# A change to a kernel

A Trainium2 kernel in raw Bass. Each change is traced through the code before it is run; then its result is given, and at the end why.

## The inputs

From the reference program:

~~~python
D_MODEL = 1024
BATCH = 1
SEQ = 512
DEPTH = 1
D_MIX = D_MODEL
GLA_HEADS = 4
GLA_DV = D_MIX // 2 // GLA_HEADS
GLA_DK = GLA_DV // 2
GLA_LOWRANK = 16
GLA_TAU = 16.0
GLA_CHUNK = 64
SWA_HEADS = 8
SWA_KV_HEADS = 2
SWA_HD = (D_MIX - GLA_HEADS * GLA_DV) // SWA_HEADS
SWA_WINDOW = 128
D_FF = 2816
CONV_K = 3
EPS = 1e-6
GLA_Q = GLA_HEADS * GLA_DK
GLA_K = GLA_HEADS * GLA_DK
GLA_V = GLA_HEADS * GLA_DV
GLA_R = GLA_HEADS * GLA_DV
SWA_Q = SWA_HEADS * SWA_HD
SWA_K = SWA_KV_HEADS * SWA_HD
SWA_V = SWA_KV_HEADS * SWA_HD
SPLITS = (GLA_Q, GLA_K, GLA_V, GLA_R, GLA_LOWRANK, SWA_Q, SWA_K, SWA_V)
P_IN = sum(SPLITS)
DEPTH_2 = 2
HEAD_DIM = 64
FOX_HEADS = 8
NSA_HEADS = 8
NSA_KV_GROUPS = 2
NSA_GROUP_SIZE = NSA_HEADS // NSA_KV_GROUPS
CMP_BLOCK = 32
CMP_STRIDE = 16
SLC_BLOCK = 64
N_SELECT = 16
WINDOW = 512
Q_BLOCK = 128
POOL_WINDOWS = (2, 4, 8, 16)
POOL_GROUP = D_MODEL // len(POOL_WINDOWS)
FFN_HIDDEN = -(-8 * D_MODEL // (3 * 256)) * 256
RMS_EPS = 1e-6
BIG = 1e30
def setup_inputs(seed=0):
    out = dict(first_inputs(seed))
    for name, value in second_inputs(seed + 1).items():
        if name != "x":
            out[name + "_2"] = value
    return out
def setup_inputs(seed=0):
    import zlib
    import numpy as np
    out = dict(_drawn_inputs(seed))
    spreads = {}
    factors = {'b_alpha': 2.935,
     'gla_norm': 5.276,
     'q_norm': 8.0,
     'k_norm': 8.0,
     'sinks': 33.816,
     'ffn_norm': 3.578,
     'conv_b': 3.412,
     'nsa_cmp_pe_2': 6.157,
     'pool_scale_2': 3.695}
    for name, (base, spread) in spreads.items():
        noise = np.random.default_rng([zlib.crc32(name.encode()), seed]).standard_normal(out[name].shape)
        drawn = base * np.exp(spread * noise) if base else spread * noise
        out[name] = __import__('jax').numpy.asarray(drawn.astype(out[name].dtype))
    for name, factor in factors.items():
        out[name] = (out[name] * factor).astype(out[name].dtype)
    return out
~~~

## The kernel

This version passes the check below. Parts that the changes do not touch are left out, as marked.

~~~python
import numpy as np
import concourse.bass as bass
from concourse import mybir
from contextlib import ExitStack
P = 128
S = 512
D = 1024
KD = D // P
FF = 2816
KF = FF // P
WU = 8
EPS = 1e-6
HD = 64
CHUNK = 64
NCH = S // CHUNK
NB = S // P
NCMP = 31
BIG = 1e33
NHEADS = 8
SLOPE = [2.0 ** -(h + 1) for h in range(NHEADS)]
NPOOL, MAXW = 4, 16
GW = D // NPOOL
RAW, SPL = 4, 2
PHASES = [("in_a", 19), ("out_a", 8), ("up_a", 44), ("down_a", 22), ("in_b", 23), ("out_b", 8),
          ("up_b0", 44), ("down_b0", 22), ("pool", 2), ("up_b1", 44), ("down_b1", 22)]
FIRST, COUNT, ORDER = {}, {}, [p[0] for p in PHASES]
_n = 0
for _name, _c in PHASES:
    FIRST[_name], COUNT[_name] = _n, _c
    _n += _c
DOWN_END = {(KF * (m + 1) - 1) // WU: m for m in range(KD)}
DOWN_INNER = [m for m in range(KD) if KF * (m + 1) % WU]
DOWN_BASE = {"down_a": 0, "down_b0": len(DOWN_INNER), "down_b1": 2 * len(DOWN_INNER)}
FLOW = [("norm", 0), ("gemm", "in_a"), ("mix_a", 0), ("gemm", "out_a"), ("norm", 1), ("gemm", "up_a"),
        ("gemm", "down_a"), ("norm", 2), ("gemm", "in_b"), ("mix_b", 0), ("gemm", "out_b"), ("post", 3),
        ("norm", 4), ("gemm", "up_b0"), ("gemm", "down_b0"), ("post", 5), ("norm", 6), ("gemm", "pool"),
        ("post", 7), ("norm", 8), ("gemm", "up_b1"), ("gemm", "down_b1"), ("post", 9)]
GAIN = {0: "mix_norm", 1: "ffn_norm", 2: "g00", 3: "g01", 4: "g02", 5: "g03", 6: "g10", 7: "g11",
        8: "g12", 9: "g13"}
STREAMED = {1: "out_a", 2: "down_a", 3: "out_b", 5: "down_b0", 7: "pool", 9: "down_b1"}
BOUNDARY = [0, 4, 6, 8]
APPLIED = [0, 1, 2, 4, 6, 8]
POSTS = [3, 5, 7, 9]
XMODE = ("out_a", "down_a")
VEC = {}
# ... lines 46 to 51 left out
NVEC = _c
def build(nc, xT, vecs, conv, sinks, w_alpha2, pe, cmp_w1, cmp_w2, weights, yT, flow=FLOW):
    f32, f32r, bf16 = mybir.dt.float32, mybir.dt.float32r, mybir.dt.bfloat16
    ALU, ACT, AX = mybir.AluOpType, mybir.ActivationFunctionType, mybir.AxisListType
# ... lines 56 to 59 left out
    with ctx:
        def sb(name, shape, dt=f32, where=ctx):
            return where.enter_context(nc.sbuf_tensor(name, shape, dt))
        def sem(name):
            return ctx.enter_context(nc.semaphore(name))
# ... lines 65 to 70 left out
        rstd = sb("rstd", [P, S])
# ... lines 72 to 149 left out
        ps = ctx.enter_context(nc.psum_tensor("ps", [P, 8, S], f32))
        raw_ready = [sem(f"raw_ready{i}") for i in range(RAW)]
        hi_done, lo_done, unit_done = sem("hi_done"), sem("lo_done"), sem("unit_done")
        down_done = sem("down_done")
        evac = {p: sem(f"evac_{p}") for p in names}
# ... lines 155 to 157 left out
        hid = {k: sem("hidden_" + k) for k in ("tap2", "tap1", "tap0", "silu", "prod", "ahi", "alo")}
# ... lines 159 to 166 left out
        A = {k: sem("a_" + k) for k in (
# ... lines 168 to 171 left out
        B = {}
        if has_b:
            B = {k: sem("b_" + k) for k in (
# ... lines 175 to 178 left out
        BANK_MS = 4
        LN_EXP = "natural_log_exp_and_others"
        RSTD_OF = {"in_a": 0, "up_a": 1, "in_b": 2, "up_b0": 4, "pool": 6, "up_b1": 8}
        POOL_BANK, MEAN_BANK = [0, 2, 5, 0], [4, 7, 2, 3, 5, 6, 0, 1]
        if flow[-1][0] == "post":
            final_sem, final_count = x_done, 8 * (POSTS.index(flow[-1][1]) + 1)
        else:
            final_sem, final_count = evac[names[-1]], 8
        mix_unit = FIRST["in_b"]
        def units(eng, first, last, peel, step):
            for u in range(first, min(peel, last)):
                step(u, 0)
            first = max(first, peel)
            loops = (last - first) // 4
            if loops >= 2:
                with eng.Fori(0, loops) as i:
                    for u in range(first, first + 4):
                        step(u, i)
                first += 4 * loops
            for u in range(first, last):
                step(u, 0)
        def tile(buf, t):
            return buf[:, bass.ds(t * S, S)]
        def col(name, t=0):
            return vec[:, VEC[name] + t:VEC[name] + t + 1]
        def peel_of(p):
            return COUNT[p] if p[:4] == "down" else 4
        ITEMS_A = [(t, half, b) for t in range(4) for half in range(2) for b in range(NB)]
        ITEMS_B = [(br, t, half, b) for t in range(4) for half in range(2) for b in range(NB)
                   for br in ("slc", "win")]
        ITEMS_B += [("fox", t, half, b) for t in range(4) for half in range(2) for b in range(NB)]
        ZSQ, ZSK, ZSV, ZLR, ZGK, ZGQ, ZGV, ZGR = 0, 4, 5, 6, 7, 9, 11, 15
        ALONE = {"in_a": 6, "in_b": 11}
        LEAD = {"in_a": 20, "in_b": 16}
        LOOPED = {"in_a": 92, "in_b": 96}
        SPREAD = {"in_a": 34, "in_b": 86}
        NORMS_SWA = [4, 7, 10, 13, 16, 20]
        AFTER_SWA = [92, 100, 102, 104]
        BESIDE_B = [3, 2, 1, 0]
        def blocks_by(p, s):
            if p == "in_b":
                weight = [BESIDE_B[item[3]] for item in ITEMS_B[0:SPREAD[p]]]
                done = sum(weight[0:s + 1]) if s >= 0 else 0
                return LEAD[p] + (LOOPED[p] - LEAD[p]) * done // sum(weight)
            return min(LOOPED[p], LEAD[p] - (-(LOOPED[p] - LEAD[p]) * (s + 1) // SPREAD[p]))
        def finished_at(p, s):
            a = ALONE[p]
            return range(a + blocks_by(p, s - 1) // 8, a + blocks_by(p, s) // 8)
        GLA_LOGIT, GLA_KDT, GLA_SCORE, GLA_GVT = [0, 2], [9, 11], [13, 15, 17, 19], [21, 23, 25, 27]
        GLA_BANK = [4, 5, 7, 3]
        ZQ, ZKC, ZVC, ZKS, ZVS, ZKW, ZVW, ZFV, ZFQ, ZFK = 1, 5, 6, 7, 8, 9, 10, 11, 15, 19
        ZV = [ZVS, ZVW, ZFV, ZFV + 1, ZFV + 2, ZFV + 3]
        ZNC = [ZKC, ZVC, ZVS, ZVW, ZFV, ZFV + 1, ZFV + 2, ZFV + 3]
        GROUPS_B = [("nsa", t, half) for t in range(4) for half in range(2)] + [("fox", t, 0) for t in range(4)]
        NSA_KC, NSA_VC, NSA_CS, FOX_V = 1, [3, 5], [7, 9], [11, 13, 15, 17]
        NSA_CT, CT_HEADS = [18, 19, 22, 23, 26, 27, 30, 31], [0, 4, 1, 5, 2, 6, 3, 7]
        FOX_NC = [33 + 2 * h for h in range(NHEADS)]
        STORED = [(4 + t, ZQ + t) for t in range(4)] + [(t, ZFQ + t) for t in range(2)]
        SPLIT_AT = [88, 89, 89, 90, 90, 91]
        N_ITEMS_B = len(ITEMS_B)
        block = ctx.enter_context(nc.Block())
        @block.sync
        def _(sp):
            for p in names:
                n0 = FIRST[p]
                def load(u, i, p=p, n0=n0):
                    n = n0 + u
                    if n >= RAW:
                        sp.wait_ge(lo_done, n - RAW + 1 + 4 * i)
                    sp.dma_start(raw[n % RAW][:, :],
                                 weights[p][bass.ds(u + 4 * i, 1), :, :].rearrange("a p c -> (a p) c")
                                 ).then_inc(raw_ready[n % RAW], 16)
                    if n == 0:
                        for m in range(1, KD, 2):
                            sp.dma_start(x[:, m * S:m * S + S], xT[:, m * S:m * S + S]).then_inc(ld_x[m], 16)
                units(sp, 0, COUNT[p], 4, load)
            for m in range(KD):
                sp.wait_ge(final_sem, final_count - KD + m + 1)
                sp.dma_start(yT[:, m * S:m * S + S], x[:, m * S:m * S + S]).then_inc(stored, 16)
            sp.wait_ge(stored, 16 * KD)
        @block.gpsimd
        def _(pool):
            pool.dma_start(convw[:, :], conv).then_inc(ld_vec, 16)
# ... lines 262 to 264 left out
            def fill(ins):
                n_filled[0] += 1
                ins.then_inc(filled, 1)
                pool.wait_ge(filled, n_filled[0])
            def select(out, pattern, base, chan, op, value):
                return pool.affine_select(out=out, in_=out, compare_op=op, fill=value, base=base,
                                          pattern=pattern, channel_multiplier=chan)
# ... lines 272 to 292 left out
            if has_b:
                pool.wait_ge(unit_done, mix_unit + 1)
                for half in range(2):
                    rows = slice(HD * half, HD * half + HD)
# ... lines 297 to 313 left out
            if "pool" in names:
                pool.wait_ge(unit_done, FIRST["down_b0"] + COUNT["down_b0"])
                for g in range(NPOOL):
                    w = 2 << g
                    fill(pool.memset(band[:, 2 * g:2 * g + 2, :], 1.0 / w))
                    fill(pool.tensor_copy(band[:, 2 * g + 1, 0:w - 1], invc[:, 0:w - 1]))
                    pair = band[:, 2 * g:2 * g + 2, :]
                    fill(select(pair, [[0, 2], [-1, P]], w - 1, 1, ALU.is_ge, 0.0))
                    fill(pool.memset(spill[:, g, :], 1.0 / w))
                    fill(select(spill[:, g, :], [[-1, MAXW]], w - 1 - P, 1, ALU.is_ge, 0.0))
                fill(select(band[:, :, :], [[0, 2 * NPOOL], [1, P]], 0, -1, ALU.is_ge, 0.0))
                pool.tensor_tensor(band[:, :, :], band[:, :, :],
                                   ident[:, :].rearrange("p (a t) -> p a t", a=1).broadcast_to([P, 2 * NPOOL, P]),
                                   ALU.subtract).then_inc(B["band"], 1)
        @block.scalar
        def _(act):
            def split_hi(n, i):
                act.wait_ge(raw_ready[n % RAW], 16 * (n // RAW + 1 + i))
                if n >= SPL:
                    act.wait_ge(unit_done, n - SPL + 1 + 4 * i)
                act.activation(whi[n % SPL][:, :], raw[n % RAW][:, :], ACT.Copy).then_inc(hi_done, 1)
            def evacuate(p, u, i):
                n = FIRST[p] + u
                if p[:2] == "in":
                    return
                if p[:2] == "up":
                    if u % 2:
                        hidden(p, u, i)
                elif p[:4] == "down":
                    if u in DOWN_END:
                        m = DOWN_END[u]
                        if m in DOWN_INNER:
                            act.wait_ge(down_done, DOWN_BASE[p] + DOWN_INNER.index(m) + 1)
                        else:
                            act.wait_ge(unit_done, n + 1)
                        normalized(p, m, m % 4, None)
                elif p[:3] == "out":
                    act.wait_ge(unit_done, n + 1)
                    normalized(p, u, u % 4, None)
            def normalized(p, m, bank, scale):
                if p in XMODE:
                    act.wait_ge(evac[p], m + 1)
                if m >= 2:
                    act.wait_ge(sq_used, sq_base[p] + m - 1)
                src = tile(x, m) if p in XMODE else ps[:, bank, :]
                scale = 1.0 if scale is None else scale
                act.activation(sq[:, m % 2, :], src, ACT.Square, scale=scale).then_inc(sq_ready, 1)
                if p not in XMODE:
                    act.activation(tile(mt, m), ps[:, bank, :], ACT.Copy, scale=scale).then_inc(evac[p], 1)
                if p == "down_a":
                    act.activation(tile(hhi, m), tile(x, m), ACT.Copy, scale=col(GAIN[2], m)).then_inc(h_hi, 1)
            def hidden(p, u, i):
                k, f, fi = hid, u // 2, 2 * i
                done = pair_base[p] + f + fi
                if f >= 1 or p != "up_a":
                    act.wait_ge(k["prod"], done)
                if p == "up_a":
                    for s in range(2):
                        c = f + s * KF
                        act.wait_ge(evac[p], u + s + 4 * i)
                        act.activation(cvt[:, s, :], pre[:, s, :], ACT.Identity,
                                       bias=convw[:, bass.ds(3 * 2 * KF + c + fi, 1)],
                                       scale=convw[:, bass.ds(2 * 2 * KF + c + fi, 1)]).then_inc(k["tap2"], 1)
                    act.wait_ge(k["tap0"], 2 * f + 1 + 2 * fi)
                    act.activation(sil[:, :], cvt[:, 0, :], ACT.Silu).then_inc(k["silu"], 1)
                else:
                    act.wait_ge(evac[p], u + 4 * i)
                    act.activation(sil[:, :], pre[:, 0, :], ACT.Silu).then_inc(k["silu"], 1)
                act.wait_ge(k["prod"], done + 1)
                act.activation(tile(ahi, f + fi), gated[:, :], ACT.Copy).then_inc(k["ahi"], 1)
            def gemm(p):
                n0, count = FIRST[p], ALONE.get(p, COUNT[p])
                if p[:2] == "up":
                    act.preload_act_table(ACT.Silu)
                if p[:4] == "down":
                    act.preload_act_table_set(LN_EXP)
                def step(u, i):
                    split_hi(n0 + u, i)
                    evacuate(p, u - 2, i)
                units(act, 2, count, peel_of(p), step)
                for k in range(2):
                    evacuate(p, count - 2 + k, 0)
                    n = n0 + count + k
                    if n < n_units:
                        split_hi(n, 0)
            def beside(p, u):
                n = FIRST[p] + u + 2
                if n < n_units:
                    split_hi(n, 0)
            def statistics(e):
                act.wait_ge(ms_ready, e + 1)
                act.activation(rstd[:, :], ps[:, BANK_MS, :], ACT.Ln, bias=epsc[:, 0:1]).then_inc(rstd_ln, 1)
                act.wait_ge(rstd_ln, e + 1)
                act.activation(rstd[:, :], rstd[:, :], ACT.Exp, scale=-0.5).then_inc(rstd_ready, 1)
            def norm(e):
                for m in range(KD if e != 2 else 0):
# ... lines 410 to 423 left out
            def mix_a():
# ... lines 425 to 427 left out
                for j in range(6):
                    if j < 5:
                        act.wait_ge(evac[p], ZSQ + j + 1)
                        if j >= 2:
                            act.wait_ge(A["nms"], j - 1)
# ... lines 433 to 516 left out
                for t in range(4):
                    act.wait_ge(A["oc"], t + 1)
                    act.activation(tile(hhi, 4 + t), tile(za, ZSQ + t), ACT.Copy).then_inc(A["ohi"], 1)
                act.wait_ge(evac[p], COUNT[p])
                for h in range(4):
                    act.activation(tile(za, ZGR + h), tile(za, ZGR + h), ACT.Silu).then_inc(A["sig"], 1)
# ... lines 523 to 525 left out
            def mix_b():
# ... lines 527 to 545 left out
                act.preload_act_table(ACT.Gelu_apprx_tanh)
                act.wait_ge(B["hid"], 2)
                for kv in range(2):
                    act.activation(glu[:, 32 * kv:32 * kv + NCMP], ps[:, 3, 32 * kv:32 * kv + NCMP],
# ... lines 550 to 552 left out
                for s in range(N_ITEMS_B + 6):
# ... lines 554 to 601 left out
                    for k, (row, t) in enumerate(STORED):
                        if SPLIT_AT[k] == s:
                            act.wait_ge(unit_done, FIRST[p] + COUNT[p])
                            act.wait_ge(B["oc"], k + 1)
                            act.activation(tile(hhi, row), tile(zb, t), ACT.Copy).then_inc(B["ohi"], 1)
                    for u in finished_at(p, s):
                        beside(p, u)
            def pool_layer():
# ... lines 610 to 613 left out
                for g in range(NPOOL):
                    if g % 2:
                        act.wait_ge(unit_done, FIRST[p] + g // 2 + 1)
                    else:
                        act.wait_ge(B["z"], g // 2 + 1)
# ... lines 619 to 639 left out
                    pool_layer()
                elif kind == "gemm":
                    gemm(what)
                elif kind == "post":
                    statistics(what)
                elif kind == "mix_a":
                    mix_a()
                elif kind == "mix_b":
                    mix_b()
        @block.vector
        def _(dve):
            def split_lo(n, i):
                dve.wait_ge(hi_done, n + 1 + 4 * i)
                dve.tensor_tensor(wlo[n % SPL][:, :], raw[n % RAW][:, :], whi[n % SPL][:, :].bitcast(f32),
                                  ALU.subtract).then_inc(lo_done, 1)
            def summed(p, m):
                dve.wait_ge(sq_ready, sq_base[p] + m + 1)
                if m >= 1:
                    dve.wait_ge(sq_used, sq_base[p] + m)
                dve.tensor_tensor(sumsq[:, :], sumsq[:, :], sq[:, m % 2, :], ALU.add).then_inc(sq_used, 1)
            def residual(p, m, bank):
                if p in XMODE:
                    dve.tensor_tensor(tile(x, m), ps[:, bank, :], tile(x, m), ALU.add).then_inc(evac[p], 1)
                summed(p, m)
                if p == "down_a":
                    lower(2, 8 * APPLIED.index(2), m)
            def evacuate(p, u, i):
                n = FIRST[p] + u
                if p[:2] == "in":
                    z = za if p == "in_a" else zb
                    if u == 0:
                        dve.wait_ge(rstd_ready, RSTD_OF[p] + 1)
                    dve.wait_ge(unit_done, n + 1 + 4 * i)
                    bank = u % 4 if u < ALONE.get(p, COUNT[p]) else 6
                    dve.tensor_tensor(tile(z, u + 4 * i), ps[:, bank, :], rstd[:, :], ALU.mult
                                      ).then_inc(evac[p], 1)
                elif p[:2] == "up":
                    hidden(p, u, i)
                elif p[:4] == "down":
                    if u in DOWN_END:
                        m = DOWN_END[u]
                        if m in DOWN_INNER:
                            dve.wait_ge(down_done, DOWN_BASE[p] + DOWN_INNER.index(m) + 1)
                        else:
                            dve.wait_ge(unit_done, n + 1)
                        residual(p, m, m % 4)
                elif p[:3] == "out":
                    dve.wait_ge(unit_done, n + 1)
                    residual(p, u, u % 4)
            def hidden(p, u, i):
                k, f, fi = hid, u // 2, 2 * i
                done = pair_base[p] + f + fi
                if u == 0:
                    dve.wait_ge(rstd_ready, RSTD_OF[p] + 1)
                if u % 2 == 0 and f >= 1 and p != "up_a":
                    dve.wait_ge(k["silu"], done)
                if p == "up_a" and f >= 1:
                    dve.wait_ge(k["tap2"], u - 1 + 4 * i)
                dve.wait_ge(unit_done, FIRST[p] + u + 1 + 4 * i)
                dve.tensor_tensor(pre[:, u % 2, :], ps[:, u % 4, :], rstd[:, :], ALU.mult).then_inc(evac[p], 1)
                if u % 2 == 0:
                    return
                if p == "up_a":
                    for s in range(2):
                        c = f + s * KF
                        dve.wait_ge(k["tap2"], 2 * f + s + 1 + 2 * fi)
                        dve.scalar_tensor_tensor(out=cvt[:, s, 1:S], in0=pre[:, s, 0:S - 1],
                                                 scalar=convw[:, bass.ds(2 * KF + c + fi, 1)],
                                                 in1=cvt[:, s, 1:S], op0=ALU.mult, op1=ALU.add
                                                 ).then_inc(k["tap1"], 1)
                        dve.wait_ge(k["tap1"], 2 * f + s + 1 + 2 * fi)
                        dve.scalar_tensor_tensor(out=cvt[:, s, 2:S], in0=pre[:, s, 0:S - 2],
                                                 scalar=convw[:, bass.ds(c + fi, 1)],
                                                 in1=cvt[:, s, 2:S], op0=ALU.mult, op1=ALU.add
                                                 ).then_inc(k["tap0"], 1)
                    dve.wait_ge(k["tap0"], 2 * f + 2 + 2 * fi)
                    other = cvt[:, 1, :]
                else:
                    dve.wait_ge(evac[p], u + 1 + 4 * i)
                    other = pre[:, 1, :]
                dve.wait_ge(k["silu"], done + 1)
                if f >= 1 or p != "up_a":
                    dve.wait_ge(k["alo"], done)
                dve.tensor_tensor(gated[:, :], other, sil[:, :], ALU.mult).then_inc(k["prod"], 1)
                dve.wait_ge(k["ahi"], done + 1)
                dve.tensor_tensor(tile(alo, f + fi), gated[:, :], tile(ahi, f + fi).bitcast(f32),
                                  ALU.subtract).then_inc(k["alo"], 1)
            def gemm(p):
                n0, count = FIRST[p], ALONE.get(p, COUNT[p])
                if p in sq_base:
                    clear_sum(p)
                def step(u, i):
                    split_lo(n0 + u, i)
                    evacuate(p, u - 2, i)
                units(dve, 2, count, peel_of(p), step)
                for k in range(2):
                    evacuate(p, count - 2 + k, 0)
                    n = n0 + count + k
                    if n < n_units:
                        split_lo(n, 0)
            def clear_sum(p):
                e = next(e for e, q in STREAMED.items() if q == p)
                dve.memset(sumsq[:, :], 0.0).then_inc(zeroed, 1)
                dve.wait_ge(zeroed, sorted(STREAMED).index(e) + 1)
            def beside(p, u):
                evacuate(p, u, 0)
                n = FIRST[p] + u + 2
                if n < n_units:
                    split_lo(n, 0)
            def norm(e):
                if e == 0:
                    dve.wait_ge(ld_gain, 16)
                if e - 1 not in POSTS and e != 2:
                    for m in range(KD):
                        lower(e, 8 * APPLIED.index(e), m)
                if e == 0:
                    split_lo(1, 0)
            def lower(e, base, m):
                dve.wait_ge(h_hi, base + m + 1)
                dve.scalar_tensor_tensor(out=tile(hlo, m), in0=tile(x, m), scalar=col(GAIN[e], m),
                                         in1=tile(hhi, m).bitcast(f32), op0=ALU.mult, op1=ALU.subtract
                                         ).then_inc(h_lo, 1)
            def post(e):
# ... lines 763 to 765 left out
                for m in range(KD + 1):
                    if m < KD:
                        dve.scalar_tensor_tensor(out=tile(mt, m), in0=tile(mt, m), scalar=col(GAIN[e], m),
                                                 in1=rstd[:, :], op0=ALU.mult, op1=ALU.mult).then_inc(post_done, 1)
                    if m >= 1 and split:
                        lower(e + 1, 8 * APPLIED.index(e + 1), m - 1)
# ... lines 772 to 774 left out
            def mix_a():
                p = "in_a"
                for j in range(5):
                    dve.wait_ge(A["nrstd"], j + 1)
                    dve.wait_ge(evac[p], ZSQ + j + 1)
                    dve.scalar_tensor_tensor(out=tile(za, ZSQ + j), in0=tile(za, ZSQ + j),
                                             scalar=col("q_norm" if j < 4 else "k_norm"), in1=rst2[:, j % 2, :],
                                             op0=ALU.mult, op1=ALU.mult).then_inc(A["nq"], 1)
                    if j in (1, 3):
                        beside(p, ALONE[p] + j // 2)
                dve.wait_ge(ld_vec, 48)
                dve.tensor_scalar(nsink[:, :], sink[:, :], -1.0, None, ALU.mult).then_inc(A["nsink"], 1)
                dve.wait_ge(A["bias"], NHEADS)
                dve.wait_ge(A["nsink"], 1)
                dve.wait_ge(A["nq"], 5)
                for s in range(len(ITEMS_A) + 6):
# ... lines 791 to 814 left out
                    if t >= 0 and s % 8 == 3:
# ... lines 816 to 819 left out
                        for half in range(2):
# ... lines 821 to 823 left out
                            dve.tensor_tensor(view[0], view[1],
                                              fcA[:, c:c + 4].rearrange("p (b d) -> p b d", d=1)
                                              .broadcast_to([P, NB, HD]), ALU.mult).then_inc(A["swon"], 1)
                    if s in GLA_LOGIT:
                        t = GLA_LOGIT.index(s)
# ... lines 829 to 847 left out
                    if s == 7:
                        dve.wait_ge(A["ed"], 1)
                        dve.wait_ge(evac[p], ZGK + 2)
                        dve.tensor_tensor(kd[:, :], gk, kd[:, :], ALU.mult).then_inc(A["kd"], 1)
                    if s == 8:
                        dve.wait_ge(A["enb"], 1)
                        dve.wait_ge(A["kd"], 1)
                        dve.tensor_tensor(gk, gk, la[:, :], ALU.mult).then_inc(A["ke"], 1)
                    if s == 11:
                        dve.wait_ge(A["eb"], 1)
                        dve.wait_ge(evac[p], ZGQ + 2)
                        dve.scalar_tensor_tensor(out=gq, in0=gq, scalar=HD ** -0.5, in1=eb[:, :], op0=ALU.mult,
                                                 op1=ALU.mult).then_inc(A["qe"], 1)
                    if s - 1 in GLA_SCORE:
                        h = GLA_SCORE.index(s - 1)
                        dve.wait_ge(A["score"], h + 1)
                        dve.tensor_tensor(tile(aT, h).rearrange("p (b c) -> p b c", c=P),
                                          ps[:, 7, :].rearrange("p (b c) -> p b c", c=P),
                                          cmask[:, :].rearrange("p (b c) -> p b c", b=1).broadcast_to([P, NB, P]),
                                          ALU.mult).then_inc(A["masked"], 1)
                    for u in finished_at(p, s):
                        beside(p, u)
                dve.memset(state[:, :, 0, :], 0.0).then_inc(A["st"], 1)
                for n in range(NCH - 1):
                    for t in range(2):
# ... lines 873 to 876 left out
                        dve.scalar_tensor_tensor(out=state[:, t, n + 1, :], in0=state[:, t, n, :],
                                                 scalar=eb[:, c:c + 1],
                                                 in1=ps[:, 2 * t + n % 2, (n // 2) * P:(n // 2) * P + P],
                                                 op0=ALU.mult, op1=ALU.add).then_inc(A["st"], 1)
                beside(p, 17)
                for h in range(4):
# ... lines 883 to 885 left out
                    dve.scalar_tensor_tensor(out=tile(aT, h), in0=ps[:, GLA_BANK[h], :], scalar=col("gla_norm"),
                                             in1=rst2[:, h % 2, :], op0=ALU.mult, op1=ALU.mult).then_inc(A["on"], 1)
                for t in range(4):
                    dve.wait_ge(A["ohi"], t + 1)
                    dve.tensor_tensor(tile(hlo, 4 + t), tile(za, ZSQ + t), tile(hhi, 4 + t).bitcast(f32),
                                      ALU.subtract).then_inc(A["olo"], 1)
                for h in range(5):
                    if h < 4:
                        dve.wait_ge(A["on"], h + 1)
                        dve.wait_ge(A["sig"], h + 1)
                        dve.tensor_tensor(tile(aT, h), tile(aT, h), tile(za, ZGR + h), ALU.mult).then_inc(A["og"], 1)
                    if h:
                        dve.wait_ge(A["ohi"], 4 + h)
                        dve.tensor_tensor(tile(hlo, h - 1), tile(aT, h - 1), tile(hhi, h - 1).bitcast(f32),
                                          ALU.subtract).then_inc(A["olo"], 1)
            def mix_b():
                p = "in_b"
                dve.wait_ge(evac[p], ALONE[p])
                dve.tensor_scalar(sq[0:8, 0, :], zb[0:8, 0:S], vec[0:8, VEC["b_f"]:VEC["b_f"] + 1], None, ALU.add
                                  ).then_inc(B["fz"], 1)
# ... lines 906 to 923 left out
                dve.tensor_tensor_scan(sq[0:8, 2, :], invc[0:8, 0:1].broadcast_to([8, S]), sq[0:8, 0, :], 0.0,
                                       ALU.mult, ALU.add).then_inc(B["fc"], 1)
                beside(p, 11)
                beside(p, 12)
# ... lines 928 to 931 left out
                def over_keys(v):
                    return v.rearrange("p (g n) -> p g n", n=1).broadcast_to([P, 32, 32])
                dve.wait_ge(const_b, 1)
                dve.wait_ge(B["bias"], NHEADS)
                dve.wait_ge(B["hid"], 2)
                for s in range(N_ITEMS_B + 6):
                    if s < N_ITEMS_B:
# ... lines 939 to 952 left out
                    if s - 1 in NSA_CS:
                        g = NSA_CS.index(s - 1)
                        dve.wait_ge(B["cs"], g + 1)
                        for k in range(4):
                            h = 4 * g + k
                            dve.scalar_tensor_tensor(out=pc4[:, h, :], in0=distC[:, :], scalar=-8 * SLOPE[h],
                                                     in1=ps[:, 7, k * P:k * P + P],
                                                     op0=ALU.mult, op1=ALU.add).then_inc(B["cb"], 1)
                    if s == 11:
                        dve.wait_ge(B["cb"], NHEADS)
# ... lines 963 to 966 left out
                    if s == 14:
                        dve.wait_ge(B["ce"], 1)
                        dve.tensor_tensor(pc4, pc4, maskC[:, :].rearrange("p (h c) -> p h c", h=1)
                                          .broadcast_to([P, NHEADS, P]), ALU.mult).then_inc(B["ck"], 1)
                    if s == 15:
                        dve.wait_ge(B["ck"], 1)
                        dve.tensor_reduce(csum, pg, AX.X, ALU.add).then_inc(B["csum"], 1)
                    if s == 16:
# ... lines 975 to 981 left out
                        cv = csum.rearrange("p (h b) -> p h b", b=NB)
                        dve.tensor_tensor(cv, cv, cg, ALU.mult).then_inc(B["cf"], 1)
                    if s == 17:
                        dve.wait_ge(B["cf"], 3)
                        dve.tensor_tensor(pg, pg, over_keys(csum), ALU.mult).then_inc(B["cp"], 1)
                    for j, (kind, t, half) in enumerate(GROUPS_B):
                        end = 8 * (j + 1)
# ... lines 989 to 1001 left out
                        if s == end + 3:
                            dve.wait_ge(B["pv"], end)
                            dve.wait_ge(B["fac"], 3 * min(j + 1, 8) + 2 * max(j - 7, 0))
                            if kind == "nsa":
# ... lines 1006 to 1008 left out
                                dve.tensor_tensor(pr, ps[:, 4 + half, :].rearrange("p (r b d) -> p r b d", r=2, b=NB),
                                                  f.rearrange("p (b r d) -> p r b d", r=2, d=1)
                                                  .broadcast_to([P, 2, NB, HD]), ALU.mult).then_inc(B["prod"], 1)
                                dve.wait_ge(B["prod"], j + 1)
                                if t and half == 0:
# ... lines 1014 to 1016 left out
                            else:
                                dve.wait_ge(B["ot"], 4 + t)
                                for half in range(2):
                                    view = [v.rearrange("p (b h d) -> p b h d", h=2, d=HD)[:, :, half, :]
                                            for v in (sq[:, 1, :], ps[:, 4 + t % 2, :])]
                                    dve.tensor_tensor(view[0], view[1],
                                                      f[:, 4 * half:4 * half + 4].rearrange("p (b d) -> p b d", d=1)
                                                      .broadcast_to([P, NB, HD]), ALU.mult).then_inc(B["on"], 1)
                        if s == end + 5 and kind == "fox" and t >= 2:
                            dve.wait_ge(B["ohi"], 4 + t + 1)
# ... lines 1027 to 1035 left out
            def pool_layer():
# ... lines 1037 to 1039 left out
                for g in range(NPOOL):
                    if g % 2:
                        dve.wait_ge(unit_done, FIRST[p] + g // 2 + 1)
                    else:
                        dve.wait_ge(B["z"], g // 2 + 1)
                    for b in range(2, NB):
                        dve.tensor_scalar(zt[:, b, g * GW:g * GW + GW],
                                          ps[:, POOL_BANK[g] + 1, (b - 2) * GW:(b - 2) * GW + GW],
                                          rcol[:, b:b + 1], None, ALU.mult).then_inc(B["zc_dve"], 1)
                    if g == 1:
                        split_lo(FIRST[p] + 2, 0)
# ... lines 1051 to 1070 left out
        def _(pe_):
            def three(out, slot, j, hi, lo, start, stop):
                wh, wl = whi[slot][:, j * P:j * P + P], wlo[slot][:, j * P:j * P + P]
                pe_.matmul(out, wh, hi, start=start, stop=False)
                pe_.matmul(out, wh, lo, start=False, stop=False)
                return pe_.matmul(out, wl, hi, start=False, stop=stop)
            def operand_ready(p, k):
                if p in RSTD_OF:
                    pe_.wait_ge(h_lo, 8 * list(RSTD_OF).index(p) + k + 1)
                else:
                    pe_.wait_ge(A["olo"] if p == "out_a" else B["olo"], k + 1)
            def block_mm(p, u, j, bank, first, last):
                return three(ps[:, bank, :], (FIRST[p] + u) % SPL, j, tile(hhi, j), tile(hlo, j), first, last)
            def beside(p, start, end):
                for g in range(start, end):
                    u, j = ALONE[p] + g // 8, g % 8
                    if j == 0:
                        pe_.wait_ge(lo_done, FIRST[p] + u + 1)
                        if u > ALONE[p]:
                            pe_.wait_ge(evac[p], u)
                    last = block_mm(p, u, j, 6, j == 0, j == 7)
                    if j == 7:
                        last.then_inc(unit_done, 1)
            def gemm(p):
                n0 = FIRST[p]
                up = {"down_a": "up_a", "down_b0": "up_b0", "down_b1": "up_b1"}.get(p)
                def step(u, i):
                    n = n0 + u
                    slot = n % SPL
                    pe_.wait_ge(lo_done, n + 1 + 4 * i)
                    if up:
                        if u == 0:
                            pe_.wait_ge(hid["alo"], pair_base[up] + KF - 1)
                        for j in range(WU):
                            m, r = (WU * u + j) // KF, (WU * u + j) % KF
                            if r == 0 and m >= 4:
                                pe_.wait_ge(evac[p], m - 3)
                            if m == 0 and r == KF - 1:
                                pe_.wait_ge(hid["alo"], pair_base[up] + KF)
                            last = three(ps[:, m % 4, :], slot, j, tile(ahi, r), tile(alo, r), r == 0, r == KF - 1)
                            if r == KF - 1 and j < WU - 1:
                                last.then_inc(down_done, 1)
                        last.then_inc(unit_done, 1)
                        return
                    if u >= 4:
                        pe_.wait_ge(evac[p], u - 3 + 4 * i)
                    e = RSTD_OF.get(p)
                    order = [4, 5, 6, 7, 0, 1, 2, 3] if p[:3] == "out" else range(KD)
                    for k, j in enumerate(order):
                        if u == 0:
                            operand_ready(p, k)
                        last = block_mm(p, u, j, u % 4, k == 0, k == KD - 1)
                        if u == 0 and e in BOUNDARY:
                            if k == KD - 1:
                                last.then_inc(unit_done, 1)
                            squares(e, k)
                    if u == 0 and e in BOUNDARY:
                        return
                    last.then_inc(unit_done, 1)
                    if u == 0 and e is not None:
                        statistics(e)
                units(pe_, 0, ALONE.get(p, COUNT[p]), peel_of(p), step)
            def statistics(e):
                if e in STREAMED:
                    pe_.wait_ge(sq_used, sq_base[STREAMED[e]] + KD)
                    pe_.matmul(ps[:, BANK_MS, :], ones[:, :], sumsq[:, :], start=True, stop=True).then_inc(ms_ready, 1)
                    return
                for m in range(KD):
                    squares(e, m)
            def squares(e, m):
                if e == 0 and m == 0:
                    pe_.wait_ge(const_0, 1)
                pe_.wait_ge(bsq_ready, 8 * BOUNDARY.index(e) + m + 1)
                last = pe_.matmul(ps[:, BANK_MS, :], ones[:, :], sq[:, m % 2, :], start=m == 0, stop=m == KD - 1)
                last.then_inc(ms_ready if m == KD - 1 else bsq_used, 1)
            def mix_a():
                p = "in_a"
                pe_.wait_ge(ld_vec, 48)
                beside(p, 0, NORMS_SWA[0])
                pe_.wait_ge(evac[p], ZSV + 1)
                for b in range(NB):
                    last = pe_.transpose(ps[:, 7, b * P:b * P + P], za[:, ZSV * S + b * P:ZSV * S + b * P + P],
# ... lines 1153 to 1165 left out
                for s in range(len(ITEMS_A) + 6):
# ... lines 1167 to 1204 left out
                    if s in GLA_LOGIT:
                        t = GLA_LOGIT.index(s)
                        pe_.wait_ge(evac[p], ZLR + 1)
                        if t:
                            pe_.wait_ge(A["logit_b"], 1)
# ... lines 1210 to 1236 left out
                    if s in GLA_GVT:
                        h = GLA_GVT.index(s)
                        pe_.wait_ge(evac[p], ZGV + h + 1)
                        if h == 0:
                            pe_.wait_ge(A["masked"], 4)
# ... lines 1242 to 1284 left out
            def mix_b():
                p = "in_b"
                def transposed(t, bank):
                    for b in range(NB):
                        c = t * S + b * P
                        last = pe_.transpose(ps[:, bank, b * P:b * P + P], zb[:, c:c + P], ident[:, :])
                    last.then_inc(B["vt"], 1)
                pe_.wait_ge(evac[p], ALONE[p])
                for j in range(2):
                    transposed(ZV[j], j)
# ... lines 1295 to 1299 left out
                for kv in range(2):
                    for l in range(32):
                        buf = tile(zb, ZKC + kv) if l < 16 else pTB[:, kv, :]
                        by = buf.rearrange("p (n l) -> p l n", l=16)
                        for g in range(2):
                            rows = slice(HD * g, HD * g + HD)
                            last = pe_.matmul(ps[rows, 3, 32 * kv:32 * kv + NCMP], cw1[rows, kv, l * HD:l * HD + HD],
                                              by[rows, l % 16, l // 16:l // 16 + NCMP], start=l == 0, stop=l == 31)
                    last.then_inc(B["hid"], 1)
                beside(p, 8, 16)
                pe_.wait_ge(B["vt_c"], 2)
                pe_.wait_ge(B["gx"], 1)
                pe_.wait_ge(B["gelu"], 2)
                for s in range(N_ITEMS_B + 6):
                    if s < N_ITEMS_B:
# ... lines 1315 to 1320 left out
                        if kind == "fox":
                            pe_.wait_ge(evac[p], ZFK + t + 1)
                        last = pe_.matmul(ps[:, s % 2, 0:w], zb[rows, q * S + b * P:q * S + b * P + P],
                                          zb[rows, k * S:k * S + w], start=True, stop=kind != "fox")
# ... lines 1325 to 1405 left out
                    if s in FOX_V:
                        j = FOX_V.index(s)
                        pe_.wait_ge(evac[p], ZFV + j + 1)
                        if j == 0:
                            pe_.wait_ge(B["cb"], 8)
# ... lines 1411 to 1491 left out
def _tiles(w, n):
    return np.ascontiguousarray(w.reshape(KD, P, n, P).transpose(2, 1, 0, 3).reshape(n, P, KD * P))
def _pairs(w, axis):
    shape = w.shape
    w = np.moveaxis(w, axis, 0)
    w = w.reshape(2, 4, HD, -1).transpose(1, 0, 2, 3).reshape(w.shape)
    return np.moveaxis(w, 0, axis).reshape(shape)
def _down(w):
    w = w.reshape(KF, P, KD, P).transpose(2, 0, 1, 3).reshape(KF, WU, P, P)
    return np.ascontiguousarray(w.transpose(0, 2, 1, 3).reshape(KF, P, WU * P))
def _up(a, b):
    return np.ascontiguousarray(np.stack([_tiles(a, KF), _tiles(b, KF)], 1).reshape(2 * KF, P, KD * P))
def _cols(v):
    return v.reshape(-1, P).T
# ... lines 1506 to 1525 left out
    weights = {
        "in_a": _tiles(in_a, 19), "out_a": _tiles(out_a, 8),
        "up_a": _up(i["w_up"][0][:, 0:FF], i["w_up"][0][:, FF:]), "down_a": _down(i["w_down"][0]),
        "in_b": _tiles(in_b, 23), "out_b": _tiles(out_b, 8),
        "up_b0": _up(i["ffn_w_gate_2"][0], i["ffn_w_up_2"][0]), "down_b0": _down(i["ffn_w_down_2"][0]),
        "pool": np.ascontiguousarray(pw.reshape(2, P, 8 * P)),
# ... lines 1532 to 1553 left out
def program(nc, arrays, flow=FLOW):
    f32 = mybir.dt.float32
    args = {k: nc.dram_tensor(k, a.shape, f32, kind="ExternalInput").ap() for k, a in arrays.items()}
    y = nc.dram_tensor("yT", (P, KD * S), f32, kind="ExternalOutput").ap()
    weights = {p: args.pop("w_" + p) for p in ORDER}
    build(nc, weights=weights, yT=y, flow=flow, **args)
def kernel(**inputs):
    import concourse.bacc as _bacc
    from concourse.bass_utils import run_bass_kernel_spmd as _run
    arrays = arrays_of({k: np.asarray(a) for k, a in inputs.items()})
    nc = _bacc.Bacc("TRN2", target_bir_lowering=False, num_devices=1)
    program(nc, arrays)
    r = _run(nc, [arrays], core_ids=[0])
    y = np.asarray(r.results[0]["yT"])
    return np.ascontiguousarray(y.reshape(P, KD, S).transpose(2, 1, 0).reshape(1, S, D))
~~~

## The check

Each version is built for the chip and then run in the instruction-level simulator with its race detector on. The run must end, and the outputs must be finite and agree with the reference within bounds. A version can fail by a data race, a semaphore race, a deadlock, NaN or inf, wrong values, a read of memory that it has not written, or a refusal by the build. The simulator fills memory that was never written with NaN and refuses most reads of bytes that still belong to an earlier tile. The race detector takes semaphore waits and drains, with what follows from them, as order. Queue order serves between TensorE's matmuls and transposes, except in the row-tile case below; on another engine it does not order a compute instruction's write after an earlier compute instruction's read, whatever the distance. It also counts as data races, when nothing orders them, two engines on one PSUM bank and 32-partition quadrant, reads included; two matmuls from different row tiles of one tiling mode into one bank and quadrant; and two Pool instructions in which different Q7 cores both read or both write the same 16 partitions, the cores being counted from each operand's start partition. A wait on an engine's compute instruction covers its earlier compute instructions. Most reads of SBUF or PSUM bytes last written under another tensor's name are refused, padding included.

## Change 1, to the kernel above

~~~diff
--- before.py
+++ after.py
@@ -20,7 +20,7 @@
 SLOPE = [2.0 ** -(h + 1) for h in range(NHEADS)]
 NPOOL, MAXW = 4, 16
 GW = D // NPOOL
-RAW, SPL = 4, 2
+RAW, SPL, LOOP = 4, 3, 12
 PHASES = [("in_a", 19), ("out_a", 8), ("up_a", 44), ("down_a", 22), ("in_b", 23), ("out_b", 8),
           ("up_b0", 44), ("down_b0", 22), ("pool", 2), ("up_b1", 44), ("down_b1", 22)]
 FIRST, COUNT, ORDER = {}, {}, [p[0] for p in PHASES]
@@ -189,12 +189,12 @@
             for u in range(first, min(peel, last)):
                 step(u, 0)
             first = max(first, peel)
-            loops = (last - first) // 4
+            loops = (last - first) // LOOP
             if loops >= 2:
                 with eng.Fori(0, loops) as i:
-                    for u in range(first, first + 4):
+                    for u in range(first, first + LOOP):
                         step(u, i)
-                first += 4 * loops
+                first += LOOP * loops
             for u in range(first, last):
                 step(u, 0)
         def tile(buf, t):
@@ -244,9 +244,9 @@
                 def load(u, i, p=p, n0=n0):
                     n = n0 + u
                     if n >= RAW:
-                        sp.wait_ge(lo_done, n - RAW + 1 + 4 * i)
+                        sp.wait_ge(lo_done, n - RAW + 1 + LOOP * i)
                     sp.dma_start(raw[n % RAW][:, :],
-                                 weights[p][bass.ds(u + 4 * i, 1), :, :].rearrange("a p c -> (a p) c")
+                                 weights[p][bass.ds(u + LOOP * i, 1), :, :].rearrange("a p c -> (a p) c")
                                  ).then_inc(raw_ready[n % RAW], 16)
                     if n == 0:
                         for m in range(1, KD, 2):
@@ -330,7 +330,7 @@
             def split_hi(n, i):
                 act.wait_ge(raw_ready[n % RAW], 16 * (n // RAW + 1 + i))
                 if n >= SPL:
-                    act.wait_ge(unit_done, n - SPL + 1 + 4 * i)
+                    act.wait_ge(unit_done, n - SPL + 1 + LOOP * i)
                 act.activation(whi[n % SPL][:, :], raw[n % RAW][:, :], ACT.Copy).then_inc(hi_done, 1)
             def evacuate(p, u, i):
                 n = FIRST[p] + u
@@ -363,21 +363,21 @@
                 if p == "down_a":
                     act.activation(tile(hhi, m), tile(x, m), ACT.Copy, scale=col(GAIN[2], m)).then_inc(h_hi, 1)
             def hidden(p, u, i):
-                k, f, fi = hid, u // 2, 2 * i
+                k, f, fi = hid, u // 2, LOOP // 2 * i
                 done = pair_base[p] + f + fi
                 if f >= 1 or p != "up_a":
                     act.wait_ge(k["prod"], done)
                 if p == "up_a":
                     for s in range(2):
                         c = f + s * KF
-                        act.wait_ge(evac[p], u + s + 4 * i)
+                        act.wait_ge(evac[p], u + s + LOOP * i)
                         act.activation(cvt[:, s, :], pre[:, s, :], ACT.Identity,
                                        bias=convw[:, bass.ds(3 * 2 * KF + c + fi, 1)],
                                        scale=convw[:, bass.ds(2 * 2 * KF + c + fi, 1)]).then_inc(k["tap2"], 1)
                     act.wait_ge(k["tap0"], 2 * f + 1 + 2 * fi)
                     act.activation(sil[:, :], cvt[:, 0, :], ACT.Silu).then_inc(k["silu"], 1)
                 else:
-                    act.wait_ge(evac[p], u + 4 * i)
+                    act.wait_ge(evac[p], u + LOOP * i)
                     act.activation(sil[:, :], pre[:, 0, :], ACT.Silu).then_inc(k["silu"], 1)
                 act.wait_ge(k["prod"], done + 1)
                 act.activation(tile(ahi, f + fi), gated[:, :], ACT.Copy).then_inc(k["ahi"], 1)
@@ -649,7 +649,7 @@
         @block.vector
         def _(dve):
             def split_lo(n, i):
-                dve.wait_ge(hi_done, n + 1 + 4 * i)
+                dve.wait_ge(hi_done, n + 1 + LOOP * i)
                 dve.tensor_tensor(wlo[n % SPL][:, :], raw[n % RAW][:, :], whi[n % SPL][:, :].bitcast(f32),
                                   ALU.subtract).then_inc(lo_done, 1)
             def summed(p, m):
@@ -669,9 +669,9 @@
                     z = za if p == "in_a" else zb
                     if u == 0:
                         dve.wait_ge(rstd_ready, RSTD_OF[p] + 1)
-                    dve.wait_ge(unit_done, n + 1 + 4 * i)
+                    dve.wait_ge(unit_done, n + 1 + LOOP * i)
                     bank = u % 4 if u < ALONE.get(p, COUNT[p]) else 6
-                    dve.tensor_tensor(tile(z, u + 4 * i), ps[:, bank, :], rstd[:, :], ALU.mult
+                    dve.tensor_tensor(tile(z, u + LOOP * i), ps[:, bank, :], rstd[:, :], ALU.mult
                                       ).then_inc(evac[p], 1)
                 elif p[:2] == "up":
                     hidden(p, u, i)
@@ -687,15 +687,15 @@
                     dve.wait_ge(unit_done, n + 1)
                     residual(p, u, u % 4)
             def hidden(p, u, i):
-                k, f, fi = hid, u // 2, 2 * i
+                k, f, fi = hid, u // 2, LOOP // 2 * i
                 done = pair_base[p] + f + fi
                 if u == 0:
                     dve.wait_ge(rstd_ready, RSTD_OF[p] + 1)
                 if u % 2 == 0 and f >= 1 and p != "up_a":
                     dve.wait_ge(k["silu"], done)
                 if p == "up_a" and f >= 1:
-                    dve.wait_ge(k["tap2"], u - 1 + 4 * i)
-                dve.wait_ge(unit_done, FIRST[p] + u + 1 + 4 * i)
+                    dve.wait_ge(k["tap2"], u - 1 + LOOP * i)
+                dve.wait_ge(unit_done, FIRST[p] + u + 1 + LOOP * i)
                 dve.tensor_tensor(pre[:, u % 2, :], ps[:, u % 4, :], rstd[:, :], ALU.mult).then_inc(evac[p], 1)
                 if u % 2 == 0:
                     return
@@ -715,7 +715,7 @@
                     dve.wait_ge(k["tap0"], 2 * f + 2 + 2 * fi)
                     other = cvt[:, 1, :]
                 else:
-                    dve.wait_ge(evac[p], u + 1 + 4 * i)
+                    dve.wait_ge(evac[p], u + 1 + LOOP * i)
                     other = pre[:, 1, :]
                 dve.wait_ge(k["silu"], done + 1)
                 if f >= 1 or p != "up_a":
@@ -1091,13 +1091,21 @@
                     last = block_mm(p, u, j, 6, j == 0, j == 7)
                     if j == 7:
                         last.then_inc(unit_done, 1)
+            def two_units(p, e):
+                for k in range(KD):
+                    operand_ready(p, k)
+                    for u in range(2):
+                        last = block_mm(p, u, k, u, k == 0, k == KD - 1)
+                        if k == KD - 1:
+                            last.then_inc(unit_done, 1)
+                    squares(e, k)
             def gemm(p):
                 n0 = FIRST[p]
                 up = {"down_a": "up_a", "down_b0": "up_b0", "down_b1": "up_b1"}.get(p)
                 def step(u, i):
                     n = n0 + u
                     slot = n % SPL
-                    pe_.wait_ge(lo_done, n + 1 + 4 * i)
+                    pe_.wait_ge(lo_done, n + 1 + LOOP * i)
                     if up:
                         if u == 0:
                             pe_.wait_ge(hid["alo"], pair_base[up] + KF - 1)
@@ -1113,8 +1121,13 @@
                         last.then_inc(unit_done, 1)
                         return
                     if u >= 4:
-                        pe_.wait_ge(evac[p], u - 3 + 4 * i)
+                        pe_.wait_ge(evac[p], u - 3 + LOOP * i)
                     e = RSTD_OF.get(p)
+                    if p in ("up_b0", "up_b1") and u < 2:
+                        if u == 0:
+                            pe_.wait_ge(lo_done, n + 2)
+                            two_units(p, e)
+                        return
                     order = [4, 5, 6, 7, 0, 1, 2, 3] if p[:3] == "out" else range(KD)
                     for k, j in enumerate(order):
                         if u == 0:
~~~

### Trace

**1. The hunks in order.**
- Constants: `SPL` goes 2 to 3 and `LOOP = 12` is new. This touches the slots of `whi` and `wlo`.
- `units`: trips of 12 instead of 4.
- `load`: the `lo_done` wait and weight index step by `LOOP * i`.
- `split_hi`: the `unit_done` wait steps by `LOOP * i`. The `raw_ready` line is context, unchanged.
- ScalarE `hidden`: `fi = LOOP // 2 * i`, and `evac` waits by `LOOP * i`.
- `split_lo`: `hi_done` by `LOOP * i`.
- VectorE `evacuate` and `hidden`: `unit_done`, `tap2`, `evac`, tile index of `za`/`zb`.
- TensorE: new `two_units` (banks 0, 1, and 4 through `squares`), the `lo_done` and `evac` waits, and a branch for `up_b0` and `up_b1`.

**2. Which phases loop now?** `loops = (last - first) // LOOP` must be at least 2. On the load queue, `in_a` gives (19-4)//12 = 1 and `in_b` gives (23-4)//12 = 1, so both unroll. The 8-unit phases and `pool` unroll, and `down` peels everything. Only `up_a`, `up_b0` and `up_b1` loop: (44-4)//12 = 3 trips, u = 4..15 in the body, then a tail of 40..43 with i = 0. ScalarE and VectorE start at 2, peel to 4 and get the same three trips.

**3. Do static slots survive a trip?** `n % RAW`, `n % SPL`, `u % 4` and `u % 2` are fixed in the body. Twelve is a multiple of 4, 3 and 2, so each slot and bank repeats correctly. This closes by arithmetic.

**4. Is reuse of `whi` and `wlo` guarded with three slots?** `split_hi` for n waits `unit_done >= n - 2`, which means units 0..n-3 are finished. Unit n-3 is the last user of slot n%3. `split_lo` follows `hi_done >= n + 1`, which inherits that wait. The split still runs two units ahead, so this wait is looser than before but exact. The two extra buffers add 8 KiB per partition if they are 1024 four-byte words each; their allocation is in left-out lines, so no total can be formed.

**5. Do the loop counts in `hidden` hold?** For u = 5, i = 1 the real unit is 17, pair 8. f = 2 and fi = 6, sum 8. The `tap2` wait in the tap loop is 2·2 + s + 1 + 12 = 17 + s, the count for pair 8, half s. The `evac` waits on ScalarE are 4 + 1 + s + 12 when called with u odd: 17 and 18, the counts for units 16 and 17. `ahi` index f + fi = 8. These agree.

**6. Do the load's own waits hold?** `FIRST["up_a"]` is 19 + 8 = 27. In body u = 4, n = 31. For i = 1 the real unit is 43: the load waits `lo_done >= 31 - 4 + 1 + 12 = 40`, so unit 39, the former holder of `raw[3]`, has been split. The weight index is 16, correct for 43 - 27. The increment goes to `raw_ready[3]`.

**7. Does ScalarE wait for that load?** The line is
`act.wait_ge(raw_ready[n % RAW], 16 * (n // RAW + 1 + i))`.
With four units per trip each raw slot was loaded once per trip, so `+ i` was right. With twelve, each slot is loaded three times per trip.
- Trip 0, n = 31: 16·(7+1) = 128. The eighth load of slot 3 (units 3, 7, ..., 31) brings 128. Exact.
- Trip 1, real unit 43: the wait is 16·(7+1+1) = 144, already brought by unit 35. Unit 43 is the eleventh load of slot 3 and needs 176.
- Trip 2, real unit 55: the wait is 160, while 16·14 = 224 is needed.
- Tail, u = 40, n = 67, i = 0: 16·17 = 272, exact again.

So the middle and last trips wait for values two and four loads short.

**8. Does another wait close it?** In `split_hi`, real unit 43 also waits `unit_done >= 31 - 3 + 1 + 12 = 41`. That shows unit 40 was multiplied, hence `lo_done` reached 41. The load queue could have issued the DMA for 43 at `lo_done` 40, but nothing says it landed. Completion of earlier units' DMAs does not cover it either: units 40, 41 and 42 use other slots and semaphores. The Trainium skill's page on DMA says the ordering a kernel has is the completion semaphore, and only the full increment shows the data landed. ScalarE's preceding `split_hi(42)` is weak by the same two loads, so queue order adds nothing. The read of `raw[3]` for unit 43 is therefore unordered with the DMA writing unit 43. `split_lo` reads the same buffer after only `hi_done`, so VectorE is unordered too.

**9. Could the weak wait be a semaphore race first?** `raw_ready[3] >= 144` is met by a definite earlier increment of the same load sequence, and the load of 39 comes after `lo_done` of 35. The wait is merely satisfied too early. No clear is printed. A hang does not follow, since every wait here is weaker than needed.

**10. Does `two_units` deadlock or collide?** It runs for `up_b0`, long after `up_a`. It needs `lo_done >= 126` for units 124 and 125. The tail of `gemm("out_b")` issues both `split_hi` and `split_lo`, and unit 125 waits only for `unit_done >= 123`, which `out_b` supplies. For `up_b1`, parts of the pool splitting are left out. Banks 0 and 1 carry one accumulation group each, with `start` at k = 0, and `squares` uses bank 4. The first `operand_ready` follows `h_lo`, which follows the post stage and thus the former statistics. Unit 0 and unit 1 increment `unit_done` in order, and step u = 1 returns without repeating work. No fault shows.

**11. Weighing.** The fault of steps 7 and 8 is met in `up_a`, second trip, before `two_units` is reached. It does not depend on timing: no chain of waits links the DMA's completion with ScalarE's read. Stale weights could also give wrong values, but the race detector meets the unordered access first. The forecast is a data race on `raw`, between the weight DMA and ScalarE's read in `split_hi`.

Verdict before the run: it fails with a data race (chance of passing: 2 in 100).

### Result

The version failed with a data race.

~~~text
RaceCondition: Single-core race (core 0)
READ(raw3) without proper synchronization with prior op WRITE(raw3) that updates raw_ready3 to 176, but this READ only waited on raw_ready3 >= 160. The prior op is SDMA packets on HWDGE queue of SP (qSPDynamicHW) engines 0,1,2,3,4,5,6,7,8,9,10,11,12,13,14,15 (#47 on engine 0).
Prior Instruction I-130 :  SP DMACopy out=[dt.float32@raw3_set:[[1024, 128], [1, 1024]], R64[SP_bcreg0_lo:SP_bcreg0_hi]] in=[dt.float32@w_up_a_set:R[SP_tmp_128][[1024, 128], [1, 1024]], R64[SP_bcreg0_lo:SP_bcreg0_hi]] queue=qSPDynamicHW mode=Copy oob_is_err=True cce_op=AluOpType.bypass single_packet=False ant_dge_precooked=True  update:S[raw_ready3]+=16
Current Instruction I-1413 : ACT Activation wait:S[unit_done]>=R[Activation_tmp_1410] out=[dt.float32r@whi1_set:[[1024, 128], [1, 1024]]] in=[dt.float32@raw3_set:[[1024, 128], [1, 1024]], 0, 1, 0] func=ActivationFunctionType.Copy  update:S[hi_done]++1
~~~

## Trying a fix

Step 7 found this fault. The prior write's 176 belongs to unit 43's load of `raw3`; the read's 160 is the strongest count ScalarE had waited for, at unit 39, above unit 43's own 144. A trip loads each slot `LOOP // RAW` times.

~~~diff
--- before.py
+++ after.py
@@ -329,5 +329,5 @@
         def _(act):
             def split_hi(n, i):
-                act.wait_ge(raw_ready[n % RAW], 16 * (n // RAW + 1 + i))
+                act.wait_ge(raw_ready[n % RAW], 16 * (n // RAW + 1 + LOOP // RAW * i))
                 if n >= SPL:
                     act.wait_ge(unit_done, n - SPL + 1 + LOOP * i)
~~~

The middle trip's first wait on slot 3 becomes 16·(8+3) = 176 and the last trip's becomes 224, the exact loads of units 43 and 55. The tail stays exact, and no wait exceeds what the load queue brings. No space is added. The other printed loop counts already step by `LOOP`. What remains is a fault hidden later, in `two_units` or in left-out pool lines that touch the three weight slots; the printed waits show none. Chance of passing: 88 in 100.

The patched version passed the check.

The run confirms the cause and that nothing hidden behind the race fails this check; the patched version was not run on a chip. The patch cures the fault: each trip's wait counts the loads made, with no order beyond it, and nothing of the change is given up. The printed code shows no other place to mend. The pass covers `two_units` and the third slot together; neither was tested alone.

## Why change 1 failed

The rule is that a wait that counts a DMA's own full increment, made by the reader or by something that the read is ordered after, orders a read of that DMA's destination, and a count that earlier loads already meet does not; the Trainium skill's page on DMA gives the full increment as the sign that the data has landed, and the loop's arithmetic fixes the count. Before the change a trip held four units and `RAW` was 4, so `+ i` was exact. On a chip ScalarE could read the slot's former weights or a half-written tile, so the run is exposed too (not run).

The trace in hindsight. The forecast was right, and by the real cause. Step 7 decided it, and its counts hold.

Step 8 has one false statement: "`split_hi(42)` is weak by the same two loads". Unit 42 is the last body unit of trip 0 (u = 15, i = 0). It waits 16·(10+1) = 176 on slot 2, and it is that slot's eleventh load, so the wait is exact. It covers another slot's DMA, so the conclusion about unit 43 stands.

Step 2's "`down` peels everything" is false for the load queue, which passes a peel of 4 for every phase. There (22-4)//12 = 1, so `down` is still unrolled, and the conclusion that only the `up` phases loop stands.

Step 4's space sum rested on left-out allocations, and step 10 left the splits before `up_b1` open. The patched version settles both for this check, as it changes only the `raw_ready` wait. The trace named no separate second fault; the VectorE read in step 8 hangs on the same wait.

To carry over. When a loop's unroll factor changes, recount every wait that steps with the trip index, unchanged lines included. Per trip, a semaphore kept per buffer slot gains as many loads (16 each here) as the unroll factor divided by the number of slots, which is one only when the two are equal.
